# A change to a kernel

A Trainium2 kernel in raw Bass. Each change is traced through the code before it is run; then its result is given, and at the end why.

## The inputs

From the reference program:

~~~python
D_MODEL = 1024
BATCH = 1
SEQ = 512
DEPTH = 1
CHUNK = 64
CONV_CH = D_MODEL
CONV_WIDTH = 31
SG_WIDTH = D_MODEL
SG_HEADS = 8
SG_HEAD_DIM = SG_WIDTH // SG_HEADS
SG_BLOCK = 128
N_GROUPS = 4
EXPERTS_PER_GROUP = 8
N_EXPERTS = N_GROUPS * EXPERTS_PER_GROUP
TOP_K = 2
D_EXPERT = D_MODEL // 2
EXPERT_BLOCK = 256
IN_COLS = 2 * CONV_CH + 2 * SG_WIDTH + 2 * D_MODEL
EPS = 1e-6
DEPTH_2 = 2
N_META = 16
MIX_WIDTH = D_MODEL
ATTN_WIDTH = MIX_WIDTH // 2
CONV_WIDTH_2 = MIX_WIDTH - ATTN_WIDTH
HEAD_DIM = 64
N_Q_HEADS = ATTN_WIDTH // HEAD_DIM
N_KV_HEADS = 2
GROUP = N_Q_HEADS // N_KV_HEADS
KV_WIDTH = N_KV_HEADS * HEAD_DIM
CONV_GROUPS = 8
CONV_K = 3
WINDOW = 128
BLOCK = 128
LEAD_PAD = BLOCK - N_META
ROPE_THETA = 500000.0
ROT_DIM = HEAD_DIM // 4
D_FF = 4 * D_MODEL
IN_WIDTH = ATTN_WIDTH + 2 * KV_WIDTH + 3 * CONV_WIDTH_2
_drawn_inputs = setup_inputs
def setup_inputs(seed=0):
    out = dict(first_inputs(seed))
    for name, value in second_inputs(seed + 1).items():
        if name != "x":
            out[name + "_2"] = value
    return out
def setup_inputs(seed=0):
    import zlib
    import numpy as np
    out = dict(_drawn_inputs(seed))
    spreads = {}
    factors = {'sg_ln_g': 8.712,
     'b_sg': 18.482,
     'b_router_group': 50.854,
     'b_router_expert': 31.675,
     'sinks_2': 8.0,
     'conv_b': 3.312,
     'conv_ln_g': 5.864,
     'conv_ln_b': 6.898,
     'b_conv_out': 2.813,
     'sg_ln_b': 23.046,
     'b_sg_out': 3.339,
     'b_out': 3.79,
     'norm_ffn_g': 5.009}
    for name, (base, spread) in spreads.items():
        noise = np.random.default_rng([zlib.crc32(name.encode()), seed]).standard_normal(out[name].shape)
        drawn = base * np.exp(spread * noise) if base else spread * noise
        out[name] = __import__('jax').numpy.asarray(drawn.astype(out[name].dtype))
    for name, factor in factors.items():
        out[name] = (out[name] * factor).astype(out[name].dtype)
    return out
~~~

## The kernel

This version passes the check below. Parts that the changes do not touch are left out, as marked.

~~~python
from contextlib import ExitStack
import numpy as np
import concourse.bass as bass
from concourse import mybir
ALU = mybir.AluOpType
ACT = mybir.ActivationFunctionType
F32 = mybir.dt.float32
F32R = mybir.dt.float32r
I32 = mybir.dt.int32
AX_X = mybir.AxisListType.X
P = 128
D = 1024
KC = D // P
T = 512
NT = T // P
TAPS = 31
PAD = TAPS - 1
HEADS_SG = 8
GROUPS, PER_GROUP = 4, 8
EXPERTS = GROUPS * PER_GROUP
ROUTER = GROUPS + EXPERTS
EXTRA = 2 * T // P - 1
BLOCKS = EXPERTS + EXTRA
UNUSED = 4096
EPS = 1e-6
LAYERS = 2
META = 16
L = T + META
HALF = L // 2
AC = 4
QB = 5
HD = 64
QUARTERS = 4
MASKED = -1.0e30
UNIT = 1024
RAW = 8
SPLIT = 4
AHEAD = SPLIT - 1
U_A2, U_A1, U_V, U_U, U_GA, U_GB, U_SGO, U_CVO, U_OUT = range(0, 72, 8)
U_MOE = 72
PER_EXPERT = 12
U_LAST = U_MOE + EXPERTS * PER_EXPERT
U_LAYER = U_LAST + 8
PER_LAYER = 96
U_END = U_LAYER + LAYERS * PER_LAYER
UNITS = U_END + 8
DVE_CONV = 6
TAPS_PER_STEP = 5
CHAIN = 103
L_OUT, L_MLP, L_DUMMY = 18, 26, 90
COLS = {}
# ... lines 52 to 57 left out
NPAR = _n
LCOLS = {}
# ... lines 60 to 64 left out
NLPAR = _n
C_IDENT, C_BEFORE, C_ONE, C_MEAN, C_IOTA = 0, 128, 256, 384, 512
C_TOK = 640
C_GTOK = 648
C_STOK = 656
C_EPS = 664
NCONST = 665
D_MEAN, D_MEAN2, D_IDENT, D_ROT, D_COS, D_SIN = 0, 128, 256, 384, 512, 512 + L
D_MASK = (D_SIN + L, D_SIN + L + 16, D_SIN + L + 16 + 144)
D_EPS = D_MASK[2] + 256
NCONST2 = D_EPS + 1
FROM = {"silu_done": 1, "yb_ready": 1, "u_free": 1, "rot_used": 1, "kv_ready": 1,
        "pt_free": 1, "mk_ready": 1, "at2_ready": 1, "om_ready": 1, "pv_done": 1, "fr_done": 1}
class Count:
    def __init__(self, eng, sem):
        self.eng, self.sem, self.base, self.n = eng, sem, 0, 0
    def add(self, ins):
        ins.then_inc(self.sem, 1)
        self.n += 1
    def wait(self, back=0):
        need(self.eng, self.sem, self.base + self.n - back)
    def loop(self, index, first, per):
        self.start, self.per = self.n, per
        self.base, self.first = self.base + (index - first) * per, first
    def end(self, times):
        assert self.n - self.start == self.per, (self.n - self.start, self.per)
        self.base, self.n = 0, self.start + times * self.per
def need(eng, sem, value):
    if not isinstance(value, int) or value > 0:
        eng.wait_ge(sem, value)
def program(nc, W, xT, par, lpar, cst, cst2, bv, bs, wsT, wr, rb, metaT, out):
    with ExitStack() as ctx:
        def sem(name):
            return ctx.enter_context(nc.semaphore(name))
        start = nc.sbuf_base + (-nc.sbuf_base) % 64
        size = (nc.sbuf_usable_end - start) // 64 * 64
        ctx.enter_context(nc.sbuf_tensor("arena", [P, size // 4], F32, align_bytes=64))
        where = {}
        class Map:
            def __init__(self, at):
                self.at = at
            def put(self, name, shape, dt=F32):
                n = 4
                for s in shape[1:]:
                    n *= s
                where[name] = self.at
                t = nc.alloc_sbuf_tensor_at(name, shape, dt, offset=self.at)
                self.at += (n + 63) // 64 * 64
                assert self.at <= start + size, (name, self.at - start - size)
                return t
        m = Map(start)
        raw = m.put("raw", [P, RAW, UNIT])
        w_hi = m.put("w_hi", [P, SPLIT, UNIT], F32R)
        w_lo = m.put("w_lo", [P, SPLIT, UNIT], F32R)
        x_hi = m.put("x_hi", [P, KC, L], F32R)
        x_lo = m.put("x_lo", [P, KC, L], F32R)
# ... lines 121 to 179 left out
        c2 = m.put("c2", [P, NCONST2])
# ... lines 181 to 186 left out
        sq2 = m.put("sq2", [P, 2, L])
        rstd2 = Map(where["kb"]).put("rstd2", [P, L])
# ... lines 189 to 194 left out
        cb = m.put("cb", [P, AC, L])
        up = m.put("up", [P, AC, L + 2])
        yat = m.put("yat", [P, AC, L])
# ... lines 198 to 200 left out
        dense = [ctx.enter_context(nc.psum_tensor(f"dense{i}", [P, 2, 512], F32)) for i in range(2)]
        pair = ctx.enter_context(nc.psum_tensor("pair", [P, 2, 512], F32))
        duo = ctx.enter_context(nc.psum_tensor("duo", [P, 2, 512], F32))
        hrows = nc.dram_tensor("hrows", [T, D], F32).ap()
        y2 = nc.dram_tensor("y2", [2 * T, D], F32).ap()
# ... lines 206 to 214 left out
        S = {n: sem(n) for n in names}
        raw_in = [S[f"raw_in{i}"] for i in range(4)]
        dense_free = [S["dense_free0"], S["dense_free1"]]
# ... lines 218 to 221 left out
        def col(name, i):
            return pars[:, COLS[name] + i:COLS[name] + i + 1]
        def lcol(name, i, n=1):
            return lp[:, LCOLS[name] + i:LCOLS[name] + i + n]
        halves = ((0, HALF), (HALF, HALF))
        whole = ((0, T),)
        FEED = 56
        USES = 45
        SQS = 36
        VALS = 52
        STEPS = 14
        def item(i):
            n, g = i // 2, i % 2
            q0 = 0 if n == 0 else META + P * (n - 1)
            own = (n, q0, META if n == 0 else P)
            keys = [own] if n == 0 else [(n - 1, max(q0 - P, 0), META if n == 1 else P), own]
            return n, g, q0, own[2], keys
        pt_order = []
        for s in range(STEPS):
            if s >= 5 and s % 2 == 1:
                pt_order.append((s - 5) // 2)
            if 0 <= s - 1 < 10:
                pt_order += [(s - 1, 0), (s - 1, 1)]
        PTS = len(pt_order)
        ptseq = lambda i, hp: pt_order.index((i, hp))
        atseq = lambda n: pt_order.index(n)
        class Part:
            def __init__(self, u, u8=None):
                self.u, self.u8 = u, u // RAW if u8 is None else u8
        MOE = lambda k: Part(U_MOE + k * 24, U_MOE // RAW + k * 3)
        LAYER = lambda l, q=0: Part(U_LAYER + l * PER_LAYER + q * 16, U_LAYER // RAW + l * (PER_LAYER // RAW) + q * 2)
        @block.sync
        def _(sp):
            sp.dma_start(stage[:, :, :], xT).then_inc(S["x_in"], 16)
            sp.dma_start(pars[:, :], par).then_inc(S["const_in"], 16)
            sp.dma_start(consts[:, :], cst).then_inc(S["const_in"], 16)
            for i in range(4):
                sp.dma_start(raw[:, 2 * i:2 * i + 2, :],
                             W[2 * i:2 * i + 2].rearrange("u p n -> p u n")).then_inc(raw_in[i], 16)
            with sp.Fori(1, UNITS // RAW) as r:
                for i in range(4):
                    sp.wait_ge(S["w_ready"], (r - 1) * RAW + 2 * i + 2)
                    sp.dma_start(raw[:, 2 * i:2 * i + 2, :],
                                 W[bass.ds(r * RAW + 2 * i, 2)].rearrange("u p n -> p u n")).then_inc(raw_in[i], 16)
            sp.wait_ge(S["fr_done"], 8 * LAYERS + 1)
            sp.dma_start(out, res[:, :, META:]).then_inc(S["out_done"], 16)
            sp.wait_ge(S["out_done"], 16)
        def barrier(eng, n):
            eng.drain().then_inc(S["phase"], 1)
            eng.wait_ge(S["phase"], 4 * n)
        @block.gpsimd
        def _(pool):
# ... lines 274 to 308 left out
            def gather(e):
                if e >= 2:
                    pool.wait_ge(S["xt_done"], e - 1)
                if e == 0:
                    pool.wait_ge(S["idx_ready"], 1)
                pool.indirect_dma_start(
                    out=xg[:, e % 2, :], out_offset=None, in_=hrows,
                    in_offset=bass.IndirectOffsetOnAxis(ap=idx[:, e:e + 1], axis=0),
                    bounds_check=T - 1, oob_is_err=False).then_inc(xg_in[e % 2], 16)
            def scatter(e, src, done):
                pool.indirect_dma_start(
                    out=y2, out_offset=bass.IndirectOffsetOnAxis(ap=idx[:, BLOCKS + e:BLOCKS + e + 1], axis=0),
                    in_=src, in_offset=None,
                    bounds_check=2 * T - 1, oob_is_err=False).then_inc(done, 16)
# ... lines 323 to 349 left out
            barrier(pool, 2)
            pool.dma_start(res[:, :, 0:META], metaT).then_inc(S["meta_in"], 16)
            pool.dma_start(c2[:, :], cst2).then_inc(S["meta_in"], 16)
            pool.wait_ge(S["meta_in"], 32)
            barrier(pool, 3)
# ... lines 355 to 361 left out
                pool.memset(fb[:, :, :], 0.0).then_inc(S["fb_zero"], 1)
        @block.tensor
        def _(pe):
            def dense_unit(w, j, use, which, parts, hi, lo, fed=None):
                need(pe, S["w_ready"], w.u + j + 1)
                need(pe, dense_free[which], use)
                s = j % SPLIT
                for kc in range(KC):
                    if fed is not None:
                        need(pe, S["x_ready"], fed + kc + 1)
                    c = slice(kc * P, (kc + 1) * P)
                    for wt, x in ((w_hi, hi), (w_hi, lo), (w_lo, hi)):
                        for h, (t0, n) in enumerate(parts):
                            last = pe.matmul(dense[which][:, h, 0:n], wt[:, s, c], x[:, kc, t0:t0 + n],
                                             start=(kc == 0 and wt is w_hi and x is hi),
                                             stop=(kc == KC - 1 and wt is w_lo))
                last.then_inc(S["unit_done"], 1)
            def sums(chunks, n0, ones, src, parts, ready="sq_ready", used="sq_used", only=None):
                for c in range(chunks) if only is None else only:
                    need(pe, S[ready], n0 + c + 1)
                    for h, (t0, n) in enumerate(parts):
                        last = pe.matmul(pair[:, h, 0:n], ones, src(c)[:, t0:t0 + n], start=(c == 0), stop=(c == chunks - 1))
                    last.then_inc(S[used], 1)
            pe.drain().then_inc(S["pv_done"], FROM["pv_done"])
            mean = consts[:, C_MEAN:C_MEAN + P]
            ident = consts[:, C_IDENT:C_IDENT + P]
            pe.wait_ge(S["const_in"], 32)
            sums(KC, 0, mean, lambda c: sq[:, c % 2, :], whole)
            def run(u0, fed=None):
                for m in range(8):
                    d = (u0 if u0 < U_V else u0 - 8) + m
                    dense_unit(Part(u0), m, d // 2, d % 2, whole, x_hi, x_lo, fed if m == 0 else None)
# ... lines 394 to 465 left out
            def rows_to_columns(e, par):
                need(pe, xg_in[par], 16 * (e // 2 + 1) if isinstance(e, int) else 16 * e)
                for c in range(KC):
                    last = pe.transpose(pair[:, c // 4, (c % 4) * P:(c % 4 + 1) * P], xg[:, par, c * P:(c + 1) * P], ident)
                last.then_inc(S["xt_done"], 1)
# ... lines 471 to 502 left out
            def down(w, ju, j, par, e):
                pe.wait_ge(S["w_ready"], w.u + ju + 1)
                if j == 0:
                    pe.wait_ge(S["at_ready"], e + 1)
                for x, wt in ((at_hi, w_hi), (at_hi, w_lo), (at_lo, w_hi)):
                    for h in range(2):
                        last = pe.matmul(dense[1][:, h, :], x[:, par, j, :], wt[:, ju % SPLIT, h * 512:(h + 1) * 512],
                                         start=(j == 0 and x is at_hi and wt is w_hi), stop=(j == 3 and x is at_lo))
                last.then_inc(S["unit_done"], 1)
# ... lines 512 to 558 left out
            with pe.Fori(0, LAYERS) as l:
                w = LAYER(l)
                n0 = 4 * KC + l * SQS
                fed0 = 32 + l * FEED
                use = lambda d: 32 + l * USES + d // 2
                sums(KC, n0, cmean, sqs, halves)
                for j in range(5):
                    dense_unit(w, j, use(j), j % 2, halves, x_hi, x_lo, fed0 if j == 0 else None)
                    need(pe, dense_free[j % 2], use(j) + 1)
                    need(pe, S["rot_used"], l * 5 + j + 1)
                    src = qb[:, j, :] if j < 4 else kb[:, :]
                    for h, (t0, n) in enumerate(halves):
                        last = pe.matmul(pair[:, h, 0:n], rotm, src[:, t0:t0 + n], start=True, stop=True)
                    last.then_inc(S["rot_done"], 1)
                need(pe, S["w_ready"], w.u + 6)
                need(pe, dense_free[1], use(5))
                for t in range(QB):
                    t0, n = (0, META) if t == 0 else (META + P * (t - 1), P)
# ... lines 577 to 579 left out
                                             wt[:, 5 % SPLIT, kc * P:(kc + 1) * P],
                                             start=(kc == 0 and x is x_hi and wt is w_hi), stop=(kc == KC - 1 and x is x_lo))
                last.then_inc(S["unit_done"], 1)
                need(pe, dense_free[1], use(5) + 1)
                pe.wait_ge(S["kv_ready"], l * 5 + 5 + 1)
                def narrow_need(n, sem, value):
                    if n == 0:
                        value = pe.to_reg(value)
                        pe.wait_ge(S["const_in"], 32)
                    need(pe, sem, value)
                def transposes(i, hp):
                    n, g, q0, nq, keys = item(i)
                    if hp == 0:
                        pe.wait_ge(S["ex_done"], l * 10 + i + 1)
                    narrow_need(n, S["pt_free"], l * PTS + ptseq(i, hp) + 1)
                    k0 = 0
                    for kt, (_, _, nk) in enumerate(keys):
                        for h in range(2):
                            o = (2 * kt + h) * P
                            last = pe.transpose(pair[0:nk, 1, o:o + nq], sc[0:nq, i % 2, 2 * hp + h, k0:k0 + nk], c2[0:nq, D_IDENT:D_IDENT + nq])
                        k0 += nk
                    last.then_inc(S["pt_done"], 1)
                for s in range(STEPS):
                    if s < 10:
                        n, g, q0, nq, keys = item(s)
                        narrow_need(n, S["mk_ready"], l * 10 + s + 1)
                        k0, nk = keys[0][1], sum(x[2] for x in keys)
                        for h in range(4):
                            r = slice(g * HD, (g + 1) * HD)
                            last = pe.matmul(duo[0:nq, h // 2, (h % 2) * 256:(h % 2) * 256 + nk], qb[r, h, q0:q0 + nq],
                                             kb[r, k0:k0 + nk], start=True, stop=True)
                        last.then_inc(S["sc_done"], 1)
                    if s >= 5 and s % 2 == 1:
                        n = (s - 5) // 2
                        nq = META if n == 0 else P
                        pe.wait_ge(S["o_ready"], l * QB + n + 1)
                        narrow_need(n, S["pt_free"], l * PTS + atseq(n) + 1)
                        for c in range(4):
                            last = pe.transpose(pair[:, 1, c * P:c * P + nq],
                                                ot[0:nq, n % 2, 2 * c:2 * c + 2, :].rearrange("p h d -> p (h d)"), c2[0:nq, D_IDENT:D_IDENT + nq])
                        last.then_inc(S["pt_done"], 1)
                    if 0 <= s - 1 < 10:
                        transposes(s - 1, 0)
                    if s < 12:
                        j = 6 + s
                        dense_unit(w, j, use(j), j % 2, halves, x_hi, x_lo)
                    if 0 <= s - 1 < 10:
                        transposes(s - 1, 1)
                    if 0 <= s - 2 < 10:
# ... lines 629 to 634 left out
                                last = pe.matmul(pair[0:nq, 0, h * HD:(h + 1) * HD], pt[0:nk, i % 2, kt, h, 0:nq],
                                                 vb[0:nk, tile, g * HD:(g + 1) * HD], start=(kt == 0), stop=(kt == len(keys) - 1))
                        last.then_inc(S["pv_done"], 1)
                pe.wait_ge(S["pt_free"], l * PTS + PTS + 1)
                sums(4, n0 + 8, c2[:, D_MEAN2:D_MEAN2 + P], sqs, halves)
                for j in range(L_OUT, L_MLP):
                    dense_unit(w, j, use(j), j % 2, halves, x_hi, x_lo, fed0 + 8 if j == L_OUT else None)
                    if j > L_OUT:
                        sums(KC, n0 + 12, cmean, sqs, halves, only=[j - L_OUT - 1])
                sums(KC, n0 + 12, cmean, sqs, halves, only=[KC - 1])
# ... lines 645 to 660 left out
        def _(act):
            for name in ("silu_done", "yb_ready"):
                act.drain().then_inc(S[name], FROM[name])
            def tick(w, j):
                v = j + AHEAD
                act.wait_ge(raw_in[v % RAW // 2], (w.u8 + v // RAW) * 16 + 16)
                need(act, S["unit_done"], w.u + v - SPLIT + 1)
                act.activation(w_hi[:, v % SPLIT, :], raw[:, v % RAW, :], ACT.Copy).then_inc(S["hi_done"], 1)
            def high(src, dst, ready=None):
                if ready is not None:
                    act.wait_ge(S["val_ready"], ready)
                act.activation(dst, src, ACT.Copy).then_inc(S["xh_done"], 1)
            def square(n, dst, src, extra=()):
                need(act, S["sq_used"], n - 1)
                act.activation(dst, src, ACT.Square).then_inc(S["sq_ready"], 1)
            def root(n, out, src):
                act.wait_ge(S["sq_used"], n)
                act.activation(out, src, ACT.Sqrt, bias=consts[:, C_EPS:C_EPS + 1]).then_inc(S["root_ready"], 1)
            def evac(u, which, out, func, bias=0.0):
                act.wait_ge(S["unit_done"], u + 1)
                return act.activation(out, dense[which][:, 0, :], func, bias=bias)
# ... lines 682 to 762 left out
            def columns(e, par):
                act.wait_ge(S["xt_done"], e + 1)
                act.activation(xt_hi[:, par, :, :].rearrange("p c t -> p (c t)"),
                               pair[:, :, :].rearrange("p a b -> p (a b)"), ACT.Copy).then_inc(S["xth_done"], 1)
            def results(done, par, scattered):
                act.wait_ge(S["unit_done"], done)
                need(act, ys_out[par], scattered)
                act.activation(yb[:, par, :], dense[1][:, :, :].rearrange("p a b -> p (a b)"), ACT.Copy).then_inc(S["yb_ready"], 1)
# ... lines 771 to 801 left out
            with act.Fori(0, EXTRA) as b:
                with act.If(extra > b):
# ... lines 804 to 807 left out
                    act.wait_ge(S["bx_done"], b + 1)
                    act.activation(bx[:, :, :].rearrange("p c t -> p (c t)"), pair[:, :, :].rearrange("p a b -> p (a b)"), ACT.Copy).then_inc(S["bx_ready"], 1)
                    act.wait_ge(S["bgu_done"], b + 1)
                    act.activation(gs[:, :], dense[0][:, 0, :], ACT.Silu).then_inc(S["bg_ready"], 1)
                    act.wait_ge(S["bs_done"], b + 1)
                    act.activation(ba[:, :, :].rearrange("p c t -> p (c t)"), duo[:, 0, :], ACT.Copy).then_inc(S["bat_ready"], 1)
                    act.wait_ge(S["bd_done"], b + 1)
                    act.activation(yb[:, 0, :], dense[1][:, :, :].rearrange("p a b -> p (a b)"), ACT.Copy).then_inc(S["by_ready"], 1)
# ... lines 816 to 820 left out
            barrier(act, 3)
            def two(ap):
                return ap.rearrange("p (h t) -> p h t", h=2)
            with act.Fori(0, LAYERS) as l:
                w = LAYER(l)
                n0 = 4 * KC + l * SQS
                v0 = 4 * KC + l * VALS
                used = lambda d: 32 + l * USES + d // 2
                def root2(n):
                    act.wait_ge(S["sq_used"], n)
                    act.activation(two(rstd2[:, :]), pair[:, :, 0:HALF], ACT.Sqrt, bias=c2[:, D_EPS:D_EPS + 1]
                                   ).then_inc(S["root_ready"], 1)
                def copy_out(w, j, out, func=ACT.Copy):
                    act.wait_ge(S["unit_done"], w.u + j + 1)
                    act.activation(two(out), dense[j % 2][:, :, 0:HALF], func).then_inc(dense_free[j % 2], 1)
                act.wait_ge(S["fr_done"], l * 8 + 1)
                for c in range(KC):
# ... lines 838 to 847 left out
                act.activation(vb[:, 1:4, :], dense[1][:, 0, P:4 * P].rearrange("p (t c) -> p t c", t=3), ACT.Copy)
                act.activation(vb[:, 4, :], dense[1][:, 1, 0:P], ACT.Copy).then_inc(dense_free[1], 1)
                def weights_out(i, hp):
                    n, g, q0, nq, keys = item(i)
                    act.wait_ge(S["pt_done"], l * PTS + ptseq(i, hp) + 1)
                    if i:
                        need(act, S["pv_done"], l * 10 + i)
                    for kt, (_, _, nk) in enumerate(keys):
                        last = act.activation(pt[0:nk, i % 2, kt, 2 * hp:2 * hp + 2, 0:nq],
                                              pair[0:nk, 1, 2 * kt * P:(2 * kt + 2) * P].rearrange("p (h t) -> p h t", h=2)[:, :, 0:nq],
                                              ACT.Copy)
                    last.then_inc(S["pt_free"], 1)
                for s in range(STEPS):
                    if s < 12:
# ... lines 862 to 864 left out
                    if s < 10:
                        n, g, q0, nq, keys = item(s)
                        nk = sum(x[2] for x in keys)
                        act.wait_ge(S["mk_ready"], l * 10 + s + 2)
                        for h in range(4):
                            row = sc[0:nq, s % 2, h, 0:nk]
# ... lines 871 to 873 left out
                        copy_out(w, 6 + s, (bb if s < 4 else cb)[:, s % 4, :])
                    if 0 <= s - 1 < 10:
                        weights_out(s - 1, 1)
                    if s >= 4 and s % 2 == 0:
                        n = (s - 4) // 2
                        nq = META if n == 0 else P
                        act.wait_ge(S["om_ready"], l * QB + n + 2)
                        act.activation(orr[0:nq, 1:2], orr[0:nq, 0:1], ACT.Sqrt, bias=c2[0:nq, D_EPS:D_EPS + 1], scale=1.0 / 512
                                       ).then_inc(S["os_ready"], 1)
                for c in range(4):
                    act.wait_ge(S["cv_ready"], l * 4 + c + 1)
                    square(n0 + 8 + c, sq2[:, c % 2, :], cb[:, c, :])
                root2(n0 + 12)
                act.wait_ge(S["pt_free"], l * PTS + PTS + 1)
                act.wait_ge(S["unit_done"], w.u + L_OUT)
                for c in range(4):
                    high(yat[:, c, :], x_hi[:, c, :])
                for c in range(4):
                    high(cb[:, c, :], x_hi[:, 4 + c, :], v0 + 8 + c + 1)
                for m in range(8):
                    j = L_OUT + m
                    tick(w, j)
                    copy_out(w, j, fb[:, m, :])
                    act.wait_ge(dense_free[j % 2], used(j) + 1)
                    square(n0 + 12 + m, sq2[:, m % 2, :], fb[:, m, :])
                root2(n0 + 20)
# ... lines 900 to 906 left out
                with act.Fori(0, QUARTERS) as q:
                    wq = LAYER(l, q)
                    vq = v0 + 20 + q * 8
                    for m in range(8):
                        tick(wq, L_MLP + m)
                        if m:
# ... lines 913 to 915 left out
                            if m >= 2:
                                act.wait_ge(S["val_ready"], vq + m - 1)
                        copy_out(wq, L_MLP + m, rl[:, m % 2, :], ACT.Relu)
                    high(val2[:, 7 % 3, :], k_hi[:, 7, :], vq + 8)
# ... lines 920 to 923 left out
                for c in range(KC):
                    act.wait_ge(dense_free[c % 2], used(48 + L_MLP + 8 + c) + 1)
                    square(n0 + 28 + c, sq2[:, c % 2, :], fb[:, c, :])
                root2(n0 + 36)
        @block.vector
        def _(dve):
# ... lines 930 to 932 left out
            def step(ins):
                dc.add(ins)
                dc.wait()
            def tick(w, j):
                v = j + AHEAD
                dve.wait_ge(S["hi_done"], w.u + v + 1)
                dve.tensor_tensor(w_lo[:, v % SPLIT, :], raw[:, v % RAW, :], w_hi[:, v % SPLIT, :].bitcast(F32),
                                  ALU.subtract).then_inc(S["w_ready"], 1)
            def low_part(n, src, hi, lo):
                dve.wait_ge(S["xh_done"], n)
                dve.tensor_tensor(lo, src, hi.bitcast(F32), ALU.subtract).then_inc(S["x_ready"], 1)
            def inverse(k, r):
                dve.wait_ge(S["root_ready"], k)
                step(dve.reciprocal(r, r))
            def scaled(out, x, gain, r):
                return dve.scalar_tensor_tensor(out, x, gain, r, ALU.mult, ALU.mult)
# ... lines 949 to 953 left out
            def feed_normed(n0, vals, xs, gain, r, hi, lo, width):
                for c in range(KC + 1):
                    if c < KC:
                        if c >= 3:
                            dve.wait_ge(S["x_ready"], n0 + c - 2)
                        scaled(vals[:, c % 3, :], xs[:, c, :], gain(c), r).then_inc(S["val_ready"], 1)
                    if c:
                        low_part(n0 + c, vals[:, (c - 1) % 3, :], hi[:, c - 1, 0:width], lo[:, c - 1, 0:width])
# ... lines 962 to 964 left out
            def convolve(n):
                for c, k in taps[done[0]:done[0] + n]:
                    if done[0] >= 2:
                        dve.wait_ge(S["conv_done"], done[0] - 1)
                    wc = col("conv_w", c * TAPS + k)
                    if k == 0:
                        ins = dve.tensor_scalar(y1[:, c, :], apad[:, c, 0:T], wc, col("conv_b", c), ALU.mult, ALU.add)
                    else:
                        ins = dve.scalar_tensor_tensor(y1[:, c, :], apad[:, c, k:k + T], wc, y1[:, c, :], ALU.mult, ALU.add)
                    ins.then_inc(S["conv_done"], 1)
                    done[0] += 1
            def gated(u, d, out, bias, gate):
                dve.wait_ge(S["unit_done"], u + 1)
                return dve.scalar_tensor_tensor(out, dense[d % 2][:, 0, :], bias, gate, ALU.add, ALU.mult)
# ... lines 979 to 990 left out
            def v_bias(h):
                for t in range(NT):
                    bank = (dense[0], dense[1], pair, duo)[2 * h + t // 2][:, t % 2, :]
                    dve.tensor_tensor(vtok[:, t, h * 512:(h + 1) * 512], bank, bv_sb[:, h * 512:(h + 1) * 512], ALU.add
                                      ).then_inc(S["v_sum"], 1)
            def v_stats(h):
                for t in range(NT):
                    dve.wait_ge(S["v_gelu"], NT * h + t + 1)
                    dc.add(dve.bn_stats(vst[:, t, h, :], vtok[:, t, h * 512:(h + 1) * 512]))
# ... lines 1000 to 1043 left out
                dve.tensor_tensor(ubuf[:, m, :], val[:, m % 2, :], ubuf[:, m, :], ALU.mult).then_inc(S["val_ready"], 1)
# ... lines 1045 to 1071 left out
                dve.tensor_tensor(gate_a[:, m, :], gate_a[:, m, :], stage[:, m, :], ALU.add).then_inc(S["val_ready"], 1)
# ... lines 1073 to 1088 left out
            R = lambda i: rs[:, i, :]
# ... lines 1090 to 1092 left out
            G, E = lg[:, :, 0:GROUPS], lg[:, :, GROUPS:ROUTER]
            def first_max(x, n, best, index):
                step(red(R(best), x, AX_X, ALU.max))
                step(tt(rt[:, 0, :, 0:n], x, wide(R(best), n), ALU.is_equal))
                step(stt(rt[:, 1, :, 0:n], rt[:, 0, :, 0:n], -64.0, over(iota(n), n), ALU.mult, ALU.add))
                step(red(R(index), rt[:, 1, :, 0:n], AX_X, ALU.min))
                step(ts(R(index), R(index), 64.0, None, ALU.add))
# ... lines 1100 to 1169 left out
            def columns(e, par):
                dve.wait_ge(S["xth_done"], e + 1)
                tt(xt_lo[:, par, :, :].rearrange("p c t -> p (c t)"), pair[:, :, :].rearrange("p a b -> p (a b)"),
                   xt_hi[:, par, :, :].rearrange("p c t -> p (c t)").bitcast(F32), ALU.subtract).then_inc(S["xt_ready"], 1)
# ... lines 1174 to 1201 left out
            def back(t):
                dve.wait_ge(S["o2_done"], t + 1)
                tok = y1[:, :, t * P:(t + 1) * P]
                tt(tok, dense[t % 2][:, :, :].rearrange("p a (c t) -> p (a c) t", t=P), tok, ALU.add).then_inc(S["x2_ready"], 1)
# ... lines 1206 to 1220 left out
            def two(ap):
                return ap.rearrange("p (h t) -> p h t", h=2)
            with dve.Fori(0, LAYERS) as l:
# ... lines 1224 to 1229 left out
                def rms(k):
                    inverse(5 + l * 5 + k, rstd2[:, :])
# ... lines 1232 to 1234 left out
                for j in range(5):
# ... lines 1236 to 1238 left out
                    need(dve, S["kv_ready"], l * 5 + j + 1)
                    dve.tensor_tensor(two(rot[:, :]), halves_of(), two(c2[:, D_SIN:D_SIN + L]), ALU.mult).then_inc(S["rot_used"], 1)
                    step(dve.tensor_tensor(q, q, c2[:, D_COS:D_COS + L], ALU.mult))
                    dve.wait_ge(S["rot_used"], l * 5 + j + 2)
                    dve.tensor_tensor(q, q, rot[:, :], ALU.add).then_inc(S["kv_ready"], 1)
                tick(w, 5)
                dve.wait_ge(S["pad_ready"], l + 1)
                for s in range(STEPS):
# ... lines 1247 to 1253 left out
                    if s < 10:
# ... lines 1255 to 1257 left out
                        if s >= 2:
                            dve.wait_ge(S["pt_done"], l * PTS + ptseq(s - 2, 1) + 1)
                        mk = D_MASK[min(n, 2)]
                        x = sc[0:nq, s % 2, :, 0:nk]
                        M = lambda i: sm[0:nq, s % 4, i, :]
# ... lines 1263 to 1266 left out
                        step(dve.tensor_tensor(M(0), M(0), sinks, ALU.max))
                        step(dve.tensor_scalar(M(1), M(0), -1.0, None, ALU.mult))
                        dve.tensor_tensor(M(2), sinks, M(0), ALU.subtract).then_inc(S["mk_ready"], 1)
                    if s >= 5 and s % 2 == 1:
                        dve.wait_ge(S["pt_done"], l * PTS + atseq(n_at := (s - 5) // 2) + 1)
                        q0, nq = (0, META) if n_at == 0 else (META + P * (n_at - 1), P)
                        dve.tensor_tensor(yat[:, :, q0:q0 + nq], pair[:, 1, :].rearrange("p (c t) -> p c t", c=4)[:, :, 0:nq],
                                          lcol("attn_g", 0, 4).unsqueeze(2).broadcast_to([P, 4, nq]), ALU.mult).then_inc(S["pt_free"], 1)
                    if s < 12:
                        tick(w, 6 + s)
                    if 0 <= s - 3 < 10:
                        i = s - 3
                        n, g, q0, nq, keys = item(i)
                        M = lambda k: sm[0:nq, i % 4, k, :]
                        dve.wait_ge(S["pv_done"], l * 10 + i + 2)
                        if n >= 2 and g == 0:
                            dve.wait_ge(S["pt_done"], l * PTS + atseq(n - 2) + 1)
                        step(dve.tensor_tensor(M(4), M(3), M(2), ALU.add))
                        step(dve.reciprocal(M(5), M(4)))
                        dve.tensor_tensor(ot[0:nq, n % 2, 4 * g:4 * g + 4, :], pair[0:nq, 0, 0:4 * HD].rearrange("p (h d) -> p h d", h=4),
                                          M(5).unsqueeze(2).broadcast_to([nq, 4, HD]), ALU.mult).then_inc(S["at2_ready"], 1)
                        if g == 1:
                            dve.wait_ge(S["at2_ready"], l * 10 + i + 2)
                            o = ot[0:nq, n % 2, :, :].rearrange("p h d -> p (h d)")
                            need(dve, S["om_ready"], l * QB + n + 1)
                            dve.scalar_tensor_tensor(rot[0:nq, 0:512], o, 1.0, o, ALU.mult, ALU.mult, accum_out=orr[0:nq, 0:1]
                                                     ).then_inc(S["om_ready"], 1)
                    if 8 <= s < 12:
                        m, j = s - 8, 6 + s
                        dve.wait_ge(S["unit_done"], w.u + j + 1)
                        dve.wait_ge(dense_free[(j - 4) % 2], used(j - 4) + 1)
                        dve.tensor_tensor(two(up[:, m, 2:]), dense[j % 2][:, :, 0:HALF], two(cb[:, m, :]), ALU.mult).then_inc(dense_free[j % 2], 1)
                        dve.wait_ge(dense_free[j % 2], used(j) + 1)
                        step(dve.tensor_scalar(cb[:, m, :], up[:, m, 0:L], lcol("conv_w", m * 3), None, ALU.mult))
                        for k in (1, 2):
                            step(dve.scalar_tensor_tensor(cb[:, m, :], up[:, m, k:k + L], lcol("conv_w", m * 3 + k), cb[:, m, :],
                                                          ALU.mult, ALU.add))
                        dve.tensor_tensor(cb[:, m, :], cb[:, m, :], bb[:, m, :], ALU.mult).then_inc(S["cv_ready"], 1)
                rms(2)
                for c in range(4):
                    scaled(cb[:, c, :], cb[:, c, :], lcol("conv_g", c), rstd2[:, :]).then_inc(S["val_ready"], 1)
                for c in range(8):
                    src = yat[:, c, :] if c < 4 else cb[:, c - 4, :]
                    low_part(x0 + 8 + c + 1, src, x_hi[:, c, :], x_lo[:, c, :])
                for m in range(8):
                    tick(w, L_OUT + m)
                def residual(n, gain, sem):
                    rms(n)
                    for c in range(KC):
                        step(scaled(fb[:, c, :], fb[:, c, :], lcol(gain, c), rstd2[:, :]))
                        dve.tensor_tensor(res[:, c, :], res[:, c, :], fb[:, c, :], ALU.add).then_inc(S[sem], 1)
# ... lines 1318 to 1321 left out
                with dve.Fori(0, QUARTERS) as q:
                    wq = LAYER(l, q)
                    xq = x0 + 24 + q * 8
                    for m in range(9):
                        if m:
                            j = L_MLP + m - 1
                            dve.wait_ge(dense_free[j % 2], 32 + l * USES + q * 8 + j // 2 + 1)
                            dve.wait_ge(S["x_ready"], xq + m - 3)
                            dve.tensor_tensor(val2[:, (m - 1) % 3, :], rl[:, (m - 1) % 2, :], rl[:, (m - 1) % 2, :], ALU.mult
                                              ).then_inc(S["val_ready"], 1)
                        tick(wq, L_MLP + m)
                        if m:
                            low_part(xq + m, val2[:, (m - 1) % 3, :], k_hi[:, m - 1, :], k_lo[:, m - 1, :])
                    for m in range(8):
# ... lines 1336 to 1339 left out
                        if m == 0:
                            dve.wait_ge(S["fb_zero"], l + 1)
                        dve.wait_ge(dense_free[j % 2], 32 + l * USES + q * 8 + j // 2 - 7)
                        dve.tensor_tensor(two(fb[:, m, :]), dense[j % 2][:, :, 0:HALF], two(fb[:, m, :]), ALU.add
                                          ).then_inc(dense_free[j % 2], 1)
                for j in range(L_DUMMY, PER_LAYER):
                    tick(w, j)
                residual(5, "mlp_post", "fr_done")
                dc.end(LAYERS)
def channels(v):
    return v.reshape(-1, P).T
def k_chunks(w):
    return w.reshape(-1, P, w.shape[-1])
def dense_units(w):
    n = w.shape[-1] // P
    return k_chunks(w).reshape(KC, P, n, P).transpose(2, 1, 0, 3).reshape(n, P, UNIT)
def half_units(w):
    return k_chunks(w).reshape(4, 2, P, 512).transpose(0, 2, 1, 3).reshape(4, P, UNIT)
def weight_stream(i):
    W = np.zeros((UNITS, P, UNIT), np.float32)
# ... lines 1360 to 1384 left out
def everywhere(a):
    return np.broadcast_to(a, (P,) + a.shape)
# ... lines 1387 to 1417 left out
    c2 = np.zeros((P, NCONST2), np.float32)
# ... lines 1419 to 1441 left out
def kernel(**inputs):
# ... lines 1443 to 1446 left out
    cst, c2 = constants()
# ... lines 1448 to 1461 left out
    for name, a in arrays.items():
        a = np.ascontiguousarray(a)
        given[f"in_{name}_dram"] = a
        args[name] = nc.dram_tensor(f"in_{name}_dram", a.shape, mybir.dt.from_np(a.dtype), kind="ExternalInput").ap()
    args["out"] = nc.dram_tensor("out_dram", (P, KC, T), F32, kind="ExternalOutput").ap()
# ... lines 1467 to 1471 left out
~~~

## The check

Each version is built for the chip and then run in the instruction-level simulator with its race detector on. The run must end, and the outputs must be finite and agree with the reference within bounds. A version can fail by a data race, a semaphore race, a deadlock, NaN or inf, wrong values, a read of memory that it has not written, or a refusal by the build. The simulator fills memory that was never written with NaN and refuses most reads of bytes that still belong to an earlier tile. The race detector takes semaphore waits and drains, with what follows from them, as order. Queue order serves between TensorE's matmuls and transposes, except in the row-tile case below; on another engine it does not order a compute instruction's write after an earlier compute instruction's read, whatever the distance. It also counts as data races, when nothing orders them, two engines on one PSUM bank and 32-partition quadrant, reads included; two matmuls from different row tiles of one tiling mode into one bank and quadrant; and two Pool instructions in which different Q7 cores both read or both write the same 16 partitions, the cores being counted from each operand's start partition. A wait on an engine's compute instruction covers its earlier compute instructions. Most reads of SBUF or PSUM bytes last written under another tensor's name are refused, padding included.

## Change 1, to the kernel above

~~~diff
--- before.py
+++ after.py
@@ -238,10 +238,12 @@
             return n, g, q0, own[2], keys
         pt_order = []
         for s in range(STEPS):
+            if 0 <= s - 1 < 10:
+                pt_order.append((s - 1, 0))
             if s >= 5 and s % 2 == 1:
                 pt_order.append((s - 5) // 2)
             if 0 <= s - 1 < 10:
-                pt_order += [(s - 1, 0), (s - 1, 1)]
+                pt_order.append((s - 1, 1))
         PTS = len(pt_order)
         ptseq = lambda i, hp: pt_order.index((i, hp))
         atseq = lambda n: pt_order.index(n)
@@ -362,25 +364,25 @@
                 pool.memset(fb[:, :, :], 0.0).then_inc(S["fb_zero"], 1)
         @block.tensor
         def _(pe):
-            def dense_unit(w, j, use, which, parts, hi, lo, fed=None):
+            def dense_unit(w, j, use, which, parts, hi, lo, fed=None, order=range(KC)):
                 need(pe, S["w_ready"], w.u + j + 1)
                 need(pe, dense_free[which], use)
                 s = j % SPLIT
-                for kc in range(KC):
+                for i, kc in enumerate(order):
                     if fed is not None:
-                        need(pe, S["x_ready"], fed + kc + 1)
+                        need(pe, S["x_ready"], fed + i + 1)
                     c = slice(kc * P, (kc + 1) * P)
                     for wt, x in ((w_hi, hi), (w_hi, lo), (w_lo, hi)):
                         for h, (t0, n) in enumerate(parts):
                             last = pe.matmul(dense[which][:, h, 0:n], wt[:, s, c], x[:, kc, t0:t0 + n],
-                                             start=(kc == 0 and wt is w_hi and x is hi),
-                                             stop=(kc == KC - 1 and wt is w_lo))
+                                             start=(i == 0 and wt is w_hi and x is hi),
+                                             stop=(i == KC - 1 and wt is w_lo))
                 last.then_inc(S["unit_done"], 1)
-            def sums(chunks, n0, ones, src, parts, ready="sq_ready", used="sq_used", only=None):
+            def sums(chunks, n0, ones, src, parts, ready="sq_ready", used="sq_used", only=None, bank=pair):
                 for c in range(chunks) if only is None else only:
                     need(pe, S[ready], n0 + c + 1)
                     for h, (t0, n) in enumerate(parts):
-                        last = pe.matmul(pair[:, h, 0:n], ones, src(c)[:, t0:t0 + n], start=(c == 0), stop=(c == chunks - 1))
+                        last = pe.matmul(bank[:, h, 0:n], ones, src(c)[:, t0:t0 + n], start=(c == 0), stop=(c == chunks - 1))
                     last.then_inc(S[used], 1)
             pe.drain().then_inc(S["pv_done"], FROM["pv_done"])
             mean = consts[:, C_MEAN:C_MEAN + P]
@@ -562,14 +564,17 @@
                 fed0 = 32 + l * FEED
                 use = lambda d: 32 + l * USES + d // 2
                 sums(KC, n0, cmean, sqs, halves)
-                for j in range(5):
-                    dense_unit(w, j, use(j), j % 2, halves, x_hi, x_lo, fed0 if j == 0 else None)
+                def rotate(j):
                     need(pe, dense_free[j % 2], use(j) + 1)
                     need(pe, S["rot_used"], l * 5 + j + 1)
                     src = qb[:, j, :] if j < 4 else kb[:, :]
                     for h, (t0, n) in enumerate(halves):
                         last = pe.matmul(pair[:, h, 0:n], rotm, src[:, t0:t0 + n], start=True, stop=True)
                     last.then_inc(S["rot_done"], 1)
+                for j in range(5):
+                    dense_unit(w, j, use(j), j % 2, halves, x_hi, x_lo, fed0 if j == 0 else None)
+                    if j:
+                        rotate(j - 1)
                 need(pe, S["w_ready"], w.u + 6)
                 need(pe, dense_free[1], use(5))
                 for t in range(QB):
@@ -580,8 +585,7 @@
                                              wt[:, 5 % SPLIT, kc * P:(kc + 1) * P],
                                              start=(kc == 0 and x is x_hi and wt is w_hi), stop=(kc == KC - 1 and x is x_lo))
                 last.then_inc(S["unit_done"], 1)
-                need(pe, dense_free[1], use(5) + 1)
-                pe.wait_ge(S["kv_ready"], l * 5 + 5 + 1)
+                rotate(4)
                 def narrow_need(n, sem, value):
                     if n == 0:
                         value = pe.to_reg(value)
@@ -599,7 +603,13 @@
                             last = pe.transpose(pair[0:nk, 1, o:o + nq], sc[0:nq, i % 2, 2 * hp + h, k0:k0 + nk], c2[0:nq, D_IDENT:D_IDENT + nq])
                         k0 += nk
                     last.then_inc(S["pt_done"], 1)
+                dense_unit(w, 6, use(6), 0, halves, x_hi, x_lo)
+                need(pe, dense_free[1], use(5) + 1)
+                pe.wait_ge(S["kv_ready"], l * 5 + 6)
                 for s in range(STEPS):
+                    if s >= 10:
+                        pe.wait_ge(S["mk_ready"], l * 10 + 11)
+                        sums(4, n0 + 8, c2[:, D_MEAN2:D_MEAN2 + P], sqs, halves, only=[s - 10], bank=duo)
                     if s < 10:
                         n, g, q0, nq, keys = item(s)
                         narrow_need(n, S["mk_ready"], l * 10 + s + 1)
@@ -609,6 +619,10 @@
                             last = pe.matmul(duo[0:nq, h // 2, (h % 2) * 256:(h % 2) * 256 + nk], qb[r, h, q0:q0 + nq],
                                              kb[r, k0:k0 + nk], start=True, stop=True)
                         last.then_inc(S["sc_done"], 1)
+                    if 0 <= s - 1 < 10:
+                        transposes(s - 1, 0)
+                    if 0 < s < 12:
+                        dense_unit(w, 6 + s, use(6 + s), s % 2, halves, x_hi, x_lo)
                     if s >= 5 and s % 2 == 1:
                         n = (s - 5) // 2
                         nq = META if n == 0 else P
@@ -618,11 +632,6 @@
                             last = pe.transpose(pair[:, 1, c * P:c * P + nq],
                                                 ot[0:nq, n % 2, 2 * c:2 * c + 2, :].rearrange("p h d -> p (h d)"), c2[0:nq, D_IDENT:D_IDENT + nq])
                         last.then_inc(S["pt_done"], 1)
-                    if 0 <= s - 1 < 10:
-                        transposes(s - 1, 0)
-                    if s < 12:
-                        j = 6 + s
-                        dense_unit(w, j, use(j), j % 2, halves, x_hi, x_lo)
                     if 0 <= s - 1 < 10:
                         transposes(s - 1, 1)
                     if 0 <= s - 2 < 10:
@@ -635,10 +644,8 @@
                                 last = pe.matmul(pair[0:nq, 0, h * HD:(h + 1) * HD], pt[0:nk, i % 2, kt, h, 0:nq],
                                                  vb[0:nk, tile, g * HD:(g + 1) * HD], start=(kt == 0), stop=(kt == len(keys) - 1))
                         last.then_inc(S["pv_done"], 1)
-                pe.wait_ge(S["pt_free"], l * PTS + PTS + 1)
-                sums(4, n0 + 8, c2[:, D_MEAN2:D_MEAN2 + P], sqs, halves)
                 for j in range(L_OUT, L_MLP):
-                    dense_unit(w, j, use(j), j % 2, halves, x_hi, x_lo, fed0 + 8 if j == L_OUT else None)
+                    dense_unit(w, j, use(j), j % 2, halves, x_hi, x_lo, fed0 + 8 if j == L_OUT else None, (4, 5, 6, 7, 0, 1, 2, 3))
                     if j > L_OUT:
                         sums(KC, n0 + 12, cmean, sqs, halves, only=[j - L_OUT - 1])
                 sums(KC, n0 + 12, cmean, sqs, halves, only=[KC - 1])
@@ -826,9 +833,9 @@
                 n0 = 4 * KC + l * SQS
                 v0 = 4 * KC + l * VALS
                 used = lambda d: 32 + l * USES + d // 2
-                def root2(n):
+                def root2(n, bank=pair):
                     act.wait_ge(S["sq_used"], n)
-                    act.activation(two(rstd2[:, :]), pair[:, :, 0:HALF], ACT.Sqrt, bias=c2[:, D_EPS:D_EPS + 1]
+                    act.activation(two(rstd2[:, :]), bank[:, :, 0:HALF], ACT.Sqrt, bias=c2[:, D_EPS:D_EPS + 1]
                                    ).then_inc(S["root_ready"], 1)
                 def copy_out(w, j, out, func=ACT.Copy):
                     act.wait_ge(S["unit_done"], w.u + j + 1)
@@ -874,22 +881,24 @@
                         copy_out(w, 6 + s, (bb if s < 4 else cb)[:, s % 4, :])
                     if 0 <= s - 1 < 10:
                         weights_out(s - 1, 1)
+                    if s >= 9:
+                        if s < 13:
+                            act.wait_ge(S["cv_ready"], l * 4 + s - 9 + 1)
+                            square(n0 + 8 + s - 9, sq2[:, (s - 9) % 2, :], cb[:, s - 9, :])
+                        else:
+                            root2(n0 + 12, duo)
                     if s >= 4 and s % 2 == 0:
                         n = (s - 4) // 2
                         nq = META if n == 0 else P
                         act.wait_ge(S["om_ready"], l * QB + n + 2)
                         act.activation(orr[0:nq, 1:2], orr[0:nq, 0:1], ACT.Sqrt, bias=c2[0:nq, D_EPS:D_EPS + 1], scale=1.0 / 512
                                        ).then_inc(S["os_ready"], 1)
-                for c in range(4):
-                    act.wait_ge(S["cv_ready"], l * 4 + c + 1)
-                    square(n0 + 8 + c, sq2[:, c % 2, :], cb[:, c, :])
-                root2(n0 + 12)
-                act.wait_ge(S["pt_free"], l * PTS + PTS + 1)
                 act.wait_ge(S["unit_done"], w.u + L_OUT)
                 for c in range(4):
+                    high(cb[:, c, :], x_hi[:, 4 + c, :], v0 + 8 + c + 1)
+                act.wait_ge(S["pt_free"], l * PTS + PTS + 1)
+                for c in range(4):
                     high(yat[:, c, :], x_hi[:, c, :])
-                for c in range(4):
-                    high(cb[:, c, :], x_hi[:, 4 + c, :], v0 + 8 + c + 1)
                 for m in range(8):
                     j = L_OUT + m
                     tick(w, j)
@@ -1267,11 +1276,6 @@
                         step(dve.tensor_tensor(M(0), M(0), sinks, ALU.max))
                         step(dve.tensor_scalar(M(1), M(0), -1.0, None, ALU.mult))
                         dve.tensor_tensor(M(2), sinks, M(0), ALU.subtract).then_inc(S["mk_ready"], 1)
-                    if s >= 5 and s % 2 == 1:
-                        dve.wait_ge(S["pt_done"], l * PTS + atseq(n_at := (s - 5) // 2) + 1)
-                        q0, nq = (0, META) if n_at == 0 else (META + P * (n_at - 1), P)
-                        dve.tensor_tensor(yat[:, :, q0:q0 + nq], pair[:, 1, :].rearrange("p (c t) -> p c t", c=4)[:, :, 0:nq],
-                                          lcol("attn_g", 0, 4).unsqueeze(2).broadcast_to([P, 4, nq]), ALU.mult).then_inc(S["pt_free"], 1)
                     if s < 12:
                         tick(w, 6 + s)
                     if 0 <= s - 3 < 10:
@@ -1291,6 +1295,16 @@
                             need(dve, S["om_ready"], l * QB + n + 1)
                             dve.scalar_tensor_tensor(rot[0:nq, 0:512], o, 1.0, o, ALU.mult, ALU.mult, accum_out=orr[0:nq, 0:1]
                                                      ).then_inc(S["om_ready"], 1)
+                    if s == STEPS - 1:
+                        rms(2)
+                        for c in range(4):
+                            scaled(cb[:, c, :], cb[:, c, :], lcol("conv_g", c), rstd2[:, :]).then_inc(S["val_ready"], 1)
+                    if s >= 5 and s % 2 == 1:
+                        n = (s - 5) // 2
+                        dve.wait_ge(S["pt_done"], l * PTS + atseq(n) + 1)
+                        q0, nq = (0, META) if n == 0 else (META + P * (n - 1), P)
+                        dve.tensor_tensor(yat[:, :, q0:q0 + nq], pair[:, 1, :].rearrange("p (c t) -> p c t", c=4)[:, :, 0:nq],
+                                          lcol("attn_g", 0, 4).unsqueeze(2).broadcast_to([P, 4, nq]), ALU.mult).then_inc(S["pt_free"], 1)
                     if 8 <= s < 12:
                         m, j = s - 8, 6 + s
                         dve.wait_ge(S["unit_done"], w.u + j + 1)
@@ -1302,12 +1316,9 @@
                             step(dve.scalar_tensor_tensor(cb[:, m, :], up[:, m, k:k + L], lcol("conv_w", m * 3 + k), cb[:, m, :],
                                                           ALU.mult, ALU.add))
                         dve.tensor_tensor(cb[:, m, :], cb[:, m, :], bb[:, m, :], ALU.mult).then_inc(S["cv_ready"], 1)
-                rms(2)
-                for c in range(4):
-                    scaled(cb[:, c, :], cb[:, c, :], lcol("conv_g", c), rstd2[:, :]).then_inc(S["val_ready"], 1)
-                for c in range(8):
+                for i, c in enumerate((4, 5, 6, 7, 0, 1, 2, 3)):
                     src = yat[:, c, :] if c < 4 else cb[:, c - 4, :]
-                    low_part(x0 + 8 + c + 1, src, x_hi[:, c, :], x_lo[:, c, :])
+                    low_part(x0 + 8 + i + 1, src, x_hi[:, c, :], x_lo[:, c, :])
                 for m in range(8):
                     tick(w, L_OUT + m)
                 def residual(n, gain, sem):
~~~

### Trace

1. Hunks in order.
- `pt_order`: `(s-1,0)` now precedes the `at` entry; `ptseq`, `atseq` change, `PTS` stays 25.
- `dense_unit` gains `order`; `x_ready` waits, `start` and `stop` follow `i`. `sums` gains `bank`.
- PE rotations: `rotate(j-1)` follows unit j and `rotate(4)` follows unit 5. Touches `pair`, `rot_used`, `rot_done`, `dense_free`.
- Unit 6 runs before the step loop, then waits on `dense_free[1]` and `kv_ready`.
- Steps 10 to 13 put the convolution sums in `duo`. `transposes(.,0)` and the dense unit go before the `at` transposes. The final `pt_free` wait and the old sums go; L_OUT units use chunk order 4..7,0..3.
- ACT: `root2` gains `bank`; squares at s=9..12, root at 13; `cb` highs precede `yat` highs.
- DVE: the `yat` evacuation moves after the s-3 block; `rms(2)` and the `cb` scaling move into s=13; `low_part` order is 4..7,0..3.

2. Does `pt_order` equal PE issue order? At s=5, PE runs `transposes(4,0)`, unit 11, at(0), `transposes(4,1)`; the list gives (4,0), 0, (4,1). At s=1 it gives (0,0),(0,1). At s=11 and 13 only at(3) and at(4) remain, indices 23 and 24. They agree. Each writer waits for `pt_free` at its index plus the initial 1, so each `pair` bank 1 use follows the evacuation of the previous one. The two incrementing engines are serialized through PE.

3. Delayed rotations: can units and rotations block each other? Unit 1 needs `w_ready` for unit 1, from before the layer; unit j+1 needs DVE tick j-2, and `rotate(j-2)` was issued after unit j-1, earlier than unit j+1. DVE lines 1236-1238 are left out, but either place of the tick there leaves this order possible. Rotate(0) overwrites `pair`, which `root2` read; unit 0 first waited for all eight `x_ready` values, which follow that root. Rotate(j) waits `rot_used` l*5+j+1, which with initial 1 means rotation j-1 was read. `dense_free[j%2] >= use(j)+1` says unit j has been copied to `qb` or `kb`; no later unit can supply that count early, because unit j+2 is not yet issued. For rotate(4), unit 5 is in `dense[1]` and the wait is on bank 0, where units 0, 2, 4 give three increments. Closed.

4. Unit 6 early: `use(6)` asks for those same three evacuations. ACT `tick(w,6)` asks `unit_done >= w.u+6`, units 0 to 5, all issued. Scores still come after `kv_ready >= l*5+6`, initial 1 plus five. In the loop `0 < s < 12` issues units 7 to 17 once each, bank `s % 2 == (6+s) % 2`.

5. Is there a wait cycle in an odd step, say s=9? PE: scores(9) needs `mk_ready` of item 8; transposes(8,0) needs the weights of item 8 from ACT step 8; unit 15 needs unit 13 out of bank 1, ACT step 7. at(2) needs `o_ready` (its producer is in a left-out line) and `pt_free`, the ACT evacuation of (8,0). Unit 14, finished in PE step 8, permits ACT's tick 15. DVE: mask 9 needs scores(9); tick 15 needs ACT's tick; the s-3 block needs pv(6), PE step 8; then `yat` needs at(2). After that transposes(8,1) proceeds and ACT does `weights_out(8,1)`. No arrow points back. The exact place of `weights_out(s-1,0)` is left out; before or after the exponentials, the chain only needs DVE's mask of the same step.

6. Does the square at ACT s=9 wait on something later? `cv_ready >= l*4+1` is conv m=0 at DVE s=8, needing unit 14 at PE s=8. At s=11, c=2 reuses `sq2` slot 0: `sq_used >= n0+9` is PE's sum for c=0 at s=10, which needs the square from ACT s=9. At s=12, c=3 needs `cv_ready` l*4+4 from DVE s=11 and `sq_used` n0+10 from PE s=11. At s=13 PE sums c=3 before at(4), so ACT's `root2(n0+12, duo)` and DVE's `rms(2)` can go; DVE then waits for at(4). `o_ready` for n=4 needs `om_ready` from DVE s=12 and ACT's s=12 root, both earlier. It ends.

7. `duo` ownership: scores(9) come from row tile 64 and DVE reads them. PE waits `mk_ready >= l*10+11`, initial 1 plus ten, so item 9 is masked and its matmuls are complete. ACT reads `duo` only after `sq_used >= n0+12`. Next layer's scores follow that read through `root_ready`, DVE and `x_ready`. The four chunks accumulate with `start=(c == 0)`; the Trainium skill says a start clears its whole bank × quadrants, and h=0 and h=1 are separate banks with no other group open. Sound.

8. `rstd2` lies on `kb`'s bytes. Its earlier write at ACT s=13 follows PE's sums, which follow scores(9), the last `kb` reader. `sq2` is its own `m.put`; lines 189 to 194, left out, show no more about overlays.

9. The in-place scaling of `cb` at s=13: ACT's squares read `cb`, and DVE's `root_ready` wait covers them as earlier instructions of that engine. It also covers DVE's own conv writes, through `cv_ready`. This matters because the Trainium skill says the Vector engine's DRAIN does not make a same-engine read-after-write safe. `step(dve.reciprocal(...))` orders `rstd2`.

10. Do high and low parts still pair? ACT emits `cb` 0..3 into chunks 4..7, then `yat` into 0..3; DVE's i=0 takes chunk 4 with `xh_done` x0+9, i=4 takes chunk 0 with x0+13. PE's i-th chunk waits `fed0+8+i+1` in the same order. `high(cb)` stays behind `unit_done >= w.u+L_OUT`, so `x_hi` is not overwritten under units 6 to 17. `val_ready` still gets four increments at v0+9..12. `high(yat)` keeps its `pt_free` wait, which covers DVE's `yat` writes for `low_part` as well.

11. The removed PE `pt_free` wait protected `pair` before sums. The next `pair` write is the sum after unit 19; unit 18 has waited for all eight `x_ready` counts, and DVE issued those after its `yat` read and after ACT's evacuations, which `pt_free` relayed. Bank 0's pv reads by DVE are earlier too.

12. Python names: the new `n`, `nq` in the `yat` block come after the last use of `M` in the step, and the next step defines them anew. The old walrus `n_at` has no other printed use. `order` covers all eight chunks, with one start and one stop.

13. Moving `yat` behind the s-3 block: that block writes `ot[n%2]` with n=(s-3)//2, while at((s-5)/2) reads the other slot. The slot reused waits for `atseq(n-2)+1` explicitly. No loss there.

14. Forecast: no fault follows from the printed lines. The riskiest access is the convolution sum put into `duo` during the steps, closed by `pe.wait_ge(S["mk_ready"], l * 10 + 11)` before it and `sq_used` before ACT's read. What remains uncertain is confined to left-out overlays and the place of left-out waits. A pass is expected.

Verdict before the run: it passes the check (chance of passing: 82 in 100).

### Result

The version passed the check.

## Why change 1 passed

A near version deadlocked:

~~~text
DeadlockException: Deadlock detected!
simulate(): machine quiescent with 15 timeline(s) still parked — deadlock:
  Core 0: DVE waits for PE, PE waits for DVE.
  The program has branches, so an instruction said to be still to come may never run.
  Core 0: DVE is stuck at I-9705 (EventSemaphore, just before kernel.py:1250): rot_done (Sem178) is 4 and must be >= 5. PE I-3554 (Matmult, kernel.py:572) adds 1 on each pass of its loop, and PE is stuck in that loop at I-3862; 3 more instructions would add to it.
[cut]
~~~

From that version to this one:

~~~diff
--- before.py
+++ after.py
@@ -586,6 +586,5 @@
                                              start=(kc == 0 and x is x_hi and wt is w_hi), stop=(kc == KC - 1 and x is x_lo))
                 last.then_inc(S["unit_done"], 1)
-                need(pe, dense_free[1], use(5) + 1)
-                pe.wait_ge(S["kv_ready"], l * 5 + 5 + 1)
+                rotate(4)
                 def narrow_need(n, sem, value):
                     if n == 0:
~~~

The risk peculiar to this change is the delayed rotation. Inside `for j in range(5)` the call is `rotate(j - 1)` under `if j:`, so the loop issues rotations 0 to 3 only. The fifth, which reads `kb[:, :]`, comes from `rotate(4)` after unit 5. It waits for `dense_free[0]` at `use(4) + 1`, met by the copies of units 0, 2 and 4, and for `rot_used` at `l * 5 + 5`. DVE can then raise `kv_ready` a fifth time, before PE asks for `l * 5 + 6`.

The near version had `pe.wait_ge(S["kv_ready"], l * 5 + 5 + 1)` in place of that call. The message shows it: `rot_done` is 4 and must be >= 5, with DVE waiting for PE and PE for DVE. In the first layer `kv_ready` could reach only 1 + 4 = 5 against a wait for 6. PE's wait at I-3862 is therefore likely that one; the printed message does not name its semaphore.

The deciding rule comes from the code and the message: the producer of a count must be issued before its own engine waits on what depends on it. Such a cycle would likely hang a chip too, since engines synchronize only through semaphores; not run there.

The trace in hindsight. The forecast was right. Step 3 decided it: it follows all five rotations, `rotate(4)` included, and step 4 counts `kv_ready` as initial 1 plus five. The result settles, for the simulator, the doubts step 14 left about hidden overlays and waits. Steps 3, 5 and 8 touched left-out lines (the tick in 1236-1238, the place of `weights_out(s - 1, 0)`, the producer of `o_ready`, overlays) and said so. Step 6 states what `o_ready` for n=4 needs without saying that its producer is left out. Step 7 takes `mk_ready` to mean that `duo` was read; the mask's lines are left out too.

To carry over. When a loop's second half is delayed by one trip, count the increments at its end: check that the last trip's half is issued after the loop and before any wait, on the same engine, for what it feeds.
